# A change to a kernel

A Trainium2 kernel in raw Bass. Each change is traced through the code before it is run; then its result is given, and at the end why.

## The inputs

From the reference program:

~~~python
D_MODEL = 1024
BATCH = 1
SEQ = 512
DEPTH = 2
DEC_BATCH = 8
DEC_SEQ = 1
PAST_LEN = 512
PAGE_SIZE = 128
N_MIXERS = 2
N_HEADS = 16
HEAD_DIM = D_MODEL // N_HEADS
D_FF = 2816
CONV_WIDTH = 31
D_PLE = 256
Q_BLOCK = 128
RMS_EPS = 1e-6
LN_EPS = 1e-5
LOGIT_BIAS_INIT = -7.0
N_ATTN_LAYERS = (DEPTH + 1) // 2
N_CONV_LAYERS = DEPTH // 2
kernel_name = "stickbreaking_conformer_macaron_step"
~~~

The reference program's inputs, by name, type and shape:

~~~text
x_prompt: float32 [1, 512, 1024]
x_sample: float32 [8, 1, 1024]
cache_k: float32 [1, 40, 128, 16, 64]
cache_v: float32 [1, 40, 128, 16, 64]
state_conv: float32 [1, 8, 30, 1024]
page_table: int32 [8, 4]
p_prompt: float32 [2, 1, 512, 256]
p_sample: float32 [2, 8, 1, 256]
norm_ffn1: float32 [2, 1024]
ffn1_wg: float32 [2, 1024, 2816]
ffn1_wu: float32 [2, 1024, 2816]
ffn1_wd: float32 [2, 2816, 1024]
norm_mix: float32 [2, 1024]
attn_w_qkv: float32 [1, 1024, 3072]
attn_q_norm: float32 [1, 64]
attn_k_norm: float32 [1, 64]
attn_logit_bias: float32 [1, 16]
attn_w_o: float32 [1, 1024, 1024]
conv_w_in: float32 [1, 1024, 2048]
conv_w_dw: float32 [1, 31, 1024]
conv_b_dw: float32 [1, 1024]
conv_ln_g: float32 [1, 1024]
conv_ln_b: float32 [1, 1024]
conv_w_out: float32 [1, 1024, 1024]
norm_ffn2: float32 [2, 1024]
ffn2_wg: float32 [2, 1024, 2816]
ffn2_wu: float32 [2, 1024, 2816]
ffn2_wd: float32 [2, 2816, 1024]
norm_ple: float32 [2, 1024]
ple_w_gate: float32 [2, 1024, 1024]
ple_w_proj: float32 [2, 256, 1024]
~~~

## The kernel

This version passes the check below. Parts that the changes do not touch are left out, as marked.

~~~python
from collections import namedtuple
from contextlib import ExitStack
import concourse.bass as bass
from concourse import mybir
F32 = mybir.dt.float32
F32R = mybir.dt.float32r
BF16 = mybir.dt.bfloat16
I32 = mybir.dt.int32
ACT = mybir.ActivationFunctionType
ALU = mybir.AluOpType
AX = mybir.AxisListType
ds = bass.ds
P = 128
D = 1024
KD = D // P
# ... lines 16 to 18 left out
TP = 512
NT = TP // P
NS = 8
T = TP + NS
HALF = T // 2
# ... lines 24 to 33 left out
GW = TP + 4 * (GROUPS - 1)
DP = 256
KP = DP // P
EPS = 1e-6
# ... lines 38 to 51 stand in the diff
VECS = 11 * KD
def build(nc, io):
    ctx = ExitStack()
    with ctx:
        def sb(name, shape, dt=F32):
            return ctx.enter_context(nc.sbuf_tensor(name, shape, dt))
        def sem(name):
            return ctx.enter_context(nc.semaphore(name))
        x = sb("x", [P, KD, T])
        w_raw = sb("w_raw", [P, 2, SLAB])
        w_hi = sb("w_hi", [P, 2, KD * P], F32R)
        w_lo = sb("w_lo", [P, 2, KD * P], F32R)
        square = sb("square", [P, 2, T])
# ... lines 65 to 86 left out
        def phase_memory(start, *specs):
            with ExitStack() as stack:
                if start:
                    stack.enter_context(nc.sbuf_tensor(f"before_{specs[0][0]}", [P, start // 4], F32))
                return [stack.enter_context(nc.sbuf_tensor(n, s, d)) for n, s, d in specs]
        h_hi, h_lo = phase_memory(R1, ("h_hi", [P, KD, T], F32R), ("h_lo", [P, KD, T], F32R))
        x_tok, xs_tok, vec_rows, tap_rows, not_before, taps_j = phase_memory(
            RA, ("x_tok", [P, NT, D], F32), ("xs_tok", [NS, D], F32), ("vec_rows", [VECS, P], F32),
            ("tap_rows", [TAPS * KD // 2, 2, P], F32), ("not_before", [P, P], F32),
# ... lines 96 to 102 stand in the diff
            ("tap4", [P, 4, KD, GROUPS], F32), ("ident4", [P, Q], F32), ("diag_made", [P, 4, GROUPS, Q], F32))
        (o_hi, o_lo, k_f, sg_p, sg_m, a_t, kc, vc, zs, runs, aw) = phase_memory(
            RA, ("o_hi", [P, KD, T], F32R), ("o_lo", [P, KD, T], F32R), ("k_f", [P, T], F32),
# ... lines 106 to 108 left out
        q_all, = phase_memory(RA, ("q_all", [P, KD, T], F32))
        g_pad, g4, own_a, own_b = phase_memory(
            RA, ("g_pad", [P, 2, PAD + TP], F32), ("g4", [P, 2, 4, GW], F32), ("own_a", [P, 2, TP], F32), ("own_b", [P, 2, TP], F32))
        y, mean_4, diag4, st_rows, st = phase_memory(
# ... lines 113 to 119 left out
        ps = ctx.enter_context(nc.psum_tensor("ps", [P, 4, 2, 512], F32))
        s_gate2, s_up2 = s_all[:, 0:2, :], s_all[:, 2:4, :]
# ... lines 122 to 138 left out
        def slot(s):
            return ps[:, s, :, 0:HALF]
# ... lines 141 to 145 left out
        slab_used = sem("slab_used")
        evac = sem("evac")
        raw_in = [[sem(f"raw_in{c}{n}") for n in range(2)] for c in range(2)]
        s_sum_ok = sem("s_sum_ok")
        part_hi = sem("part_hi")
        part_lo = sem("part_lo")
        part_mm = sem("part_mm")
        kept_ok = sem("kept_ok")
# ... lines 154 to 159 stand in the diff
        h7_lo_ok = sem("h7_lo_ok")
        h_hi_ok = sem("h_hi_ok")
        h_lo_ok = sem("h_lo_ok")
        sq_ok = sem("sq_ok")
        acc_ok = sem("acc_ok")
        stat_mm = sem("stat_mm")
        log_ok = sem("log_ok")
        rms_ok = sem("rms_ok")
        act_fn = sem("act_fn")
        prod_ok = sem("prod_ok")
        a_hi_ok = sem("a_hi_ok")
        a_lo_ok = sem("a_lo_ok")
# ... lines 172 to 194 left out
        at = {}
        slab = tile = norm = hid = xt = fn = ht = 0
        for layer in range(2):
# ... lines 198 to 228 left out
        def load_slab(sp, n, j, src, kt):
            if not isinstance(n, int) or n:
                sp.wait_ge(slab_lo, n - 1)
            dst = w_raw[:, j, 0:kt * P].rearrange("p (k c) -> p k c", k=kt)
            sp.dma_start(dst, src).then_inc(slab_in[j], 16)
        def split_hi(act, n, half, j, cols=KD * P):
# ... lines 235 to 238 left out
        def split_lo(dve, n, j, cols=KD * P):
# ... lines 240 to 242 left out
        def products(pe, out, j, w0, kts, hi, lo, k0, first, last, wait_k=None, token_halves=(0, 1)):
# ... lines 244 to 253 left out
        def x_post_act(act, at_, layer, which, m, m2):
            xm = x[:, ds(m, 1), :].rearrange("p a t -> p (a t)")
# ... lines 256 to 267 left out
        def x_add_pool(pool, at_, m, m2, first=False):
            pool.wait_ge(sq_ok, at_["xt"] + m + 1)
            if first:
                if at_["norm"]:
                    pool.wait_ge(stat_mm, at_["norm"])
                pool.tensor_copy(sumsq[:, :], square[:, m2, :]).then_inc(acc_ok, 1)
            else:
                pool.wait_ge(acc_ok, at_["xt"] + m)
                pool.tensor_tensor(sumsq[:, :], sumsq[:, :], square[:, m2, :], ALU.add).then_inc(acc_ok, 1)
# ... lines 277 to 282 left out
        def stat_act(act, a, s=3):
            act.preload_act_table_set(LOG_EXP)
            act.wait_ge(stat_mm, a["norm"] + 1)
            act.activation(halves(log_ms[:, :]), slot(s), ACT.Ln, scale=1.0 / D, bias=eps[:, 0:1]).then_inc(log_ok, 1)
            act.wait_ge(log_ok, a["norm"] + 1)
            act.activation(rms[:, :], log_ms[:, :], ACT.Exp, scale=-0.5).then_inc(rms_ok, 1)
        def scaled(dve, out, s, n):
            dve.wait_ge(slab_used, n + 1)
            dve.tensor_tensor(halves(out), slot(s), halves(rms[:, :]), ALU.mult).then_inc(evac, 1)
        def add_to_x(dve, s, n, m, factor):
            dve.wait_ge(slab_used, n + 1)
            xm = x[:, ds(m, 1), :].rearrange("p a (b n) -> p (a b) n", b=2)
# ... lines 295 to 325 stand in the diff
        def before_of(fi):
            return at[("load", "mixout", "ple", "mixout")[fi], fi // 2 if fi != 2 else 0]
        def raw(c, n):
            return w_raw1[:, n * KD * P:(n + 1) * KD * P] if c else w_raw[:, n, 0:KD * P]
        def quarter(c, n, odd):
            return raw(c, n).rearrange("p (k o c) -> p k o c", o=2, c=P)[:, :, odd, :]
        def slot_of(hi, wx, r):
# ... lines 333 to 439 stand in the diff
        def mixed_act(act, fi, m):
            layer, second = divmod(fi, 2)
            b, st = before_of(fi), h_sum[fi]
            i, n = divmod(m, 2)
            xm = x[:, m, :]
# ... lines 445 to 465 left out
        def mixed_dve(dve, fi, m):
# ... lines 467 to 473 left out
            if n == 0:
                dve.tensor_tensor(st[:, 4, :], st[:, 1, :], st[:, 0, :], ALU.subtract).then_inc(h_sum_ok, 1)
                lo(1, 0, 1)
            else:
                dve.wait_ge(h_sum_ok, 16 * fi + 4 * i + 1)
                dve.tensor_tensor(st[:, 5, :], st[:, 3, :], st[:, 4, :], ALU.subtract).then_inc(h_sum_ok, 1)
                dve.tensor_tensor(st[:, 6, :], st[:, 3, :], st[:, 1, :], ALU.subtract).then_inc(h_sum_ok, 1)
                dve.wait_ge(h_sum_ok, 16 * fi + 4 * i + 2)
# ... lines 482 to 528 stand in the diff
                ahead(0, 1, 2, 3, 4, 5)
            else:
                mixed_act(act, fi, KD - 2)
                ahead(0, 1, 2, 3)
# ... lines 533 to 662 stand in the diff
                for k in ks:
                    if s == 0:
                        pe.wait_ge(h7_lo_ok, 12 * fi + 3 * k + (1, 2, 2, 3, 3, 3, 3)[ROW[p]])
                    for n, (a, h) in enumerate(((w[0], h7_hi), (w[0], h7_lo), (w[1], h7_hi))):
                        ins = pe.matmul(out, a[:, at_k[k]:at_k[k] + P], h[:, k, ROW[p], :],
# ... lines 668 to 735 stand in the diff
                        stat_pe(pe, up, 1)
        def mixout_sp(sp):
            for m in range(2, KD):
                load_slab(sp, at["mixout", 0]["slab"] + m, m % 2, slab_src(io["attn_w_o"][0], m), KD)
        def mixout_act(act):
            n0 = at["mixout", 0]["slab"]
# ... lines 742 to 750 left out
        L = at["load", 0]
        def load_sp(sp):
            sp.dma_start(x_tok[:, :, :], io["x_prompt"][0].rearrange("(n p) f -> p n f", p=P)).then_inc(first_in[0], 16)
            sp.dma_start(xs_tok[:, :], io["x_sample"].rearrange("b a f -> (b a) f")).then_inc(first_in[0], 16)
            for which, name in enumerate(NORMS):
                r = which * 2 * KD
                sp.dma_start(vec_rows[r:r + 2 * KD, :], io[name].rearrange("l (k p) -> (l k) p", p=P)).then_inc(first_in[1], 16)
            for c, name in enumerate(("conv_b_dw", "conv_ln_g", "conv_ln_b")):
                r = (8 + c) * KD
# ... lines 760 to 767 stand in the diff
                                 io[name].rearrange("a d -> d a")).then_inc(first_in[2], 16)
            sp.dma_start(bias[0:1, :], io["attn_logit_bias"]).then_inc(first_in[2], 16)
            sp.dma_start(pages[:, :], io["page_table"].rearrange("(a b) g -> a (b g)", a=1)).then_inc(first_in[3], 16)
        def keep_taps(sp):
            sp.wait_ge(taps_j_ok, 1)
            sp.dma_start(taps_rows[:, :], taps_j[:, :, :, :].rearrange("p j k i -> p (j k i)")).then_inc(taps_rows_in, 16)
        def load_p(sp, layer):
            sp.dma_start(p_tok[:, :, :], io["p_prompt"][layer, 0].rearrange("(n p) f -> p n f", p=P)).then_inc(p_in, 16)
            sp.dma_start(ps_tok[:, :], io["p_sample"][layer].rearrange("b a f -> (b a) f")).then_inc(p_in, 16)
# ... lines 777 to 900 left out
        TURNED = UNITS + 1
# ... lines 902 to 904 left out
        def bank(hp, use):
# ... lines 906 to 981 left out
        def attn_pe(pe):
            n0, t0 = M["slab"], M["tile"]
            def part(n, j, s, kts, wait_k=None):
# ... lines 985 to 1034 left out
            def bank_free(hp, use):
                r = USES * hp + use - 4
                if r < 0:
                    return
                hp_, use_ = divmod(r, USES)
                if use_ == OS and hp_ < 2:
                    return bank_free(hp, use - 4)
                if use_ < TURNED:
                    pe.wait_ge(sg_ok, UNITS * hp_ + min(use_, UNITS - 1) + 1)
                elif use_ < OS:
                    pe.wait_ge(at_ok, UNITS * hp_ + use_ - TURNED + 1)
                elif use_ == OS:
                    pe.wait_ge(os_lo_ok, hp_ - 1)
                else:
                    pe.wait_ge(o_lo_ok, hp_ + 1)
# ... lines 1050 to 1223 left out
            n0, t0 = at["mixout", 0]["slab"], at["mixout", 0]["tile"]
# ... lines 1225 to 1236 left out
        def attn_act(act, prev):
            n0, t0 = M["slab"], M["tile"]
# ... lines 1239 to 1318 left out
            def turned(hp, u):
# ... lines 1320 to 1322 left out
                src = bank(hp, TURNED + u).rearrange("p (s t) -> p s t", s=4)
                if u < 4:
                    hd, i, c = UNIT[u][0]
                    dst = a_t[:, hd, :, i - 1, :]
# ... lines 1327 to 1406 left out
            n0, t0 = M["slab"], M["tile"]
# ... lines 1408 to 1638 left out
            n0, t0 = C["slab"], C["tile"]
# ... lines 1640 to 1710 left out
            n0, t0 = CO["slab"], CO["tile"]
# ... lines 1712 to 1817 left out
            n0, t0 = C["slab"], C["tile"]
# ... lines 1819 to 1945 left out
        def diags_pool(pool):
            n0 = at["up1", 1]["slab"]
            pool.wait_ge(slab_used, n0)
            pool.wait_ge(taps_rows_in, 16)
            for j in range(4):
                pool.dma_start(tap4[j * Q:(j + 1) * Q, :, :, :].rearrange("p g k i -> p g (k i)"),
                               taps_rows.rearrange("(g c) (j r) -> j c g r", g=4, j=4)[j]).then_inc(tap4_in, 16)
            pool.tensor_tensor(ident4[:, :], ident[:, 0:Q], ident[:, Q:2 * Q], ALU.add).then_inc(ident4_ok, 1)
            for g in (2, 3):
                pool.wait_ge(ident4_ok, g - 1)
                pool.tensor_tensor(ident4[:, :], ident4[:, :], ident[:, g * Q:(g + 1) * Q], ALU.add).then_inc(ident4_ok, 1)
            pool.wait_ge(ident4_ok, 3)
            pool.wait_ge(tap4_in, 64)
        def diag_pool(pool, k):
            if k:
                pool.wait_ge(diag_rows_in, 16 * k)
            pool.tensor_tensor(diag_made[:, :, :, :], ident4[:, :].unsqueeze(1).unsqueeze(1).broadcast_to([P, 4, GROUPS, Q]),
                               tap4[:, :, k, :].unsqueeze(3).broadcast_to([P, 4, GROUPS, Q]), ALU.mult).then_inc(diag4_ok, 1)
            pool.wait_ge(diag4_ok, k + 1)
            pool.dma_start(diag_rows[k], diag_made[:, :, :, :].rearrange("p g i c -> p (g i c)")).then_inc(diag_rows_in, 16)
# ... lines 1966 to 2021 left out
            n0, t0 = a["slab"], a["tile"]
# ... lines 2023 to 2105 left out
            n0, t0 = a["slab"], a["tile"]
# ... lines 2107 to 2133 left out
        block = ctx.enter_context(nc.Block())
# ... lines 2135 to 2169 left out
        after = {}
        for layer in LAYERS:
# ... lines 2172 to 2226 left out
    arrays, io = {}, {}
# ... lines 2228 to 2230 left out
        io[name] = nc.dram_tensor(f"in_{name}", a.shape, _mybir.dt.from_np(a.dtype), kind="ExternalInput").ap()
    for name, shape in _OUTS:
        io[name] = nc.dram_tensor(f"out_{name}", shape, _mybir.dt.float32, kind="ExternalOutput").ap()
# ... lines 2234 to 2236 left out
~~~

## The check

Each version is built for the chip and then run in the instruction-level simulator with its race detector on. The run must end, and the outputs must be finite and agree with the reference within bounds. A version can fail by a data race, a semaphore race, a deadlock, NaN or inf, wrong values, a read of memory that it has not written, or a refusal by the build. The simulator fills memory that was never written with NaN and refuses most reads of bytes that still belong to an earlier tile. The race detector takes semaphore waits and drains, with what follows from them, as order. Queue order serves between TensorE's matmuls and transposes, except in the row-tile case below; on another engine it does not order a compute instruction's write after an earlier compute instruction's read, whatever the distance. It also counts as data races, when nothing orders them, two engines on one PSUM bank and 32-partition quadrant, reads included; two matmuls from different row tiles of one tiling mode into one bank and quadrant; and two Pool instructions in which different Q7 cores both read or both write the same 16 partitions, the cores being counted from each operand's start partition. A wait on an engine's compute instruction covers its earlier compute instructions. Most reads of SBUF or PSUM bytes last written under another tensor's name are refused, padding included.

## Change 1, to the kernel above

~~~diff
--- before.py
+++ after.py
@@ -38,14 +38,14 @@
 LN_EPS = 1e-5
 SLAB = KH * P
 BLK = KD // 2 * P
-PARTS = (4, 4, 3)
+PARTS = (1, 2, 2, 2, 2, 2)
 PAIRS = sum(PARTS)
-FP = 2 * max(PARTS)
+FP = 4 * max(PARTS)
 R1, RA = 0, 2 * KD * T * 4
 RH = RA + 2 * FP * T * 4
 RW = RH + 2 * 4 * 7 * HALF * 4
 RT = RW + 8 * HALF * 4
-Step = namedtuple("Step", "kind q ql part i k0 kt")
+Step = namedtuple("Step", "kind n q part i kt")
 LOG_EXP = "natural_log_exp_and_others"
 SIGMOIDS = "sigmoid_and_others"
 NORMS = ("norm_ffn1", "norm_mix", "norm_ffn2", "norm_ple")
@@ -96,7 +96,8 @@
             ("taps_j", [P, 4, KD, GROUPS], F32))
         s_act2, wx_hi, s_sum = phase_memory(
             R1, ("s_act2", [P, 2, T], F32), ("wx_hi", [P, 3, BLK], F32R), ("s_sum", [P, 4, BLK], F32))
-        wx_lo, = phase_memory(KD * T * 4 + 2 * T * 4, ("wx_lo", [P, 3, BLK], F32R))
+        wx_lo, wd_hi, wd_lo = phase_memory(
+            2 * T * 4 + 7 * BLK * 4, ("wx_lo", [P, 3, BLK], F32R), ("wd_hi", [P, KD * P], F32R), ("wd_lo", [P, KD * P], F32R))
         a_hi, a_lo = phase_memory(RA, ("a_hi", [P, FP, T], F32R), ("a_lo", [P, FP, T], F32R))
         h7_hi, h7_lo, w_raw1, tap4, ident4, diag_made = phase_memory(
             RH, ("h7_hi", [P, 4, 7, HALF], F32R), ("h7_lo", [P, 4, 7, HALF], F32R), ("w_raw1", [P, 8 * HALF], F32),
@@ -154,6 +155,10 @@
         block_ok = sem("block_ok")
         scaled_ok = sem("scaled_ok")
         x_part = sem("x_part")
+        down_in = sem("down_in")
+        last_in = [sem(f"last_in{n}") for n in range(KD // 2)]
+        down_hi = sem("down_hi")
+        down_lo = sem("down_lo")
         h_in_ok = sem("h_in_ok")
         h_sum_ok = sem("h_sum_ok")
         h7_hi_ok = sem("h7_hi_ok")
@@ -295,31 +300,44 @@
             dve.scalar_tensor_tensor(xm, slot(s), factor, xm, ALU.mult, ALU.add).then_inc(evac, 1)
         def slab_src(w, m, k0=0, kt=KD):
             return w.rearrange("(k p) f -> p k f", p=P)[:, k0:k0 + kt, ds(m * P, P)]
+        FIRST = [sum(PARTS[:part]) for part in range(len(PARTS))]
+        LAST = len(PARTS) - 1
         PLAN = []
+        n_down = 0
         for part, pairs in enumerate(PARTS):
-            first = sum(PARTS[:part])
-            for ql in range(pairs):
-                for kind in ("gate", "up"):
-                    PLAN.append(Step(kind, first + ql, ql, part, 0, 0, KD))
-            for i in range(KD // 2):
-                PLAN.append(Step("down", first + pairs - 1, pairs - 1, part, i, 2 * first, 2 * pairs))
+            for t in range(2 * pairs):
+                q = FIRST[part] + t // 2
+                PLAN.append(Step(("gate", "up")[t % 2], 2 * q + t % 2, q, part, 0, KD))
+                if part:
+                    PLAN.append(Step("down", n_down, 0, part - 1, t, 2 * PARTS[part - 1]))
+                    n_down += 1
+        for i in range(KD // 2):
+            PLAN.append(Step("down", n_down, 0, LAST, i, 2 * PARTS[LAST]))
+            n_down += 1
         STEPS = len(PLAN)
-        LAST = len(PARTS) - 1
-        def counted(up, down):
-            n, at_step = 0, []
-            for st in PLAN:
-                at_step.append(n)
-                n += down if st.kind == "down" else up
-            at_step.append(n)
-            return lambda fi, s: fi * n + at_step[s]
-        part_at = counted(7, 2)
-        split_at = counted(6, 2)
-        sum_at = counted(4, 0)
-        kept_at = counted(3, 0)
-        block_at = counted(5, 0)
-        scale_at = counted(1, 0)
-        def x_part_at(fi, s):
-            return fi * KD * LAST + 2 * sum(st.kind == "down" and st.part < LAST for st in PLAN[:s])
+        UPS = [s for s, st in enumerate(PLAN) if st.kind != "down"]
+        DOWNS = [s for s, st in enumerate(PLAN) if st.kind == "down"]
+        KEPT_DOWNS = len(DOWNS) - KD // 2
+        def part_at(fi, s):
+            return sum(2 if st.kind == "down" else 7 for st in PLAN) * fi + sum(2 if st.kind == "down" else 7 for st in PLAN[:s])
+        def up_mm(fi, u, p):
+            return part_at(fi, UPS[u]) + p
+        def down_mm(fi, d, n):
+            return part_at(fi, DOWNS[d]) + n
+        def split_at(fi, u):
+            return 6 * (len(UPS) * fi + u)
+        def sum_at(fi, u):
+            return 4 * (len(UPS) * fi + u)
+        def kept_at(fi, u):
+            return 3 * (len(UPS) * fi + u)
+        def block_at(fi, u):
+            return 5 * (len(UPS) * fi + u)
+        def scale_at(fi, u):
+            return len(UPS) * fi + u
+        def down_at(fi, d):
+            return len(DOWNS) * fi + d
+        def x_part_at(fi, d):
+            return 2 * (KEPT_DOWNS * fi + d)
         def ffn_of(fi):
             layer, second = divmod(fi, 2)
             return layer, at[f"up{second + 1}", layer], at[f"down{second + 1}", layer]
@@ -333,107 +351,111 @@
             if r in (1, 2, 3):
                 return wx[:, r - 1, :]
             return (hi[:, 0, :], hi[:, 1, 0:BLK], hi[:, 1, BLK:])[(0, 4, 5).index(r)]
-        def down_slot(hi, wx, st, n):
-            if st.i == 1 and n == 0:
-                return wx[:, 0:2, :].rearrange("p b c -> p (b c)")[:, 0:st.kt * P]
-            return hi[:, n, 0:st.kt * P]
-        def split_source(s, r):
-            st = PLAN[s]
-            if st.kind == "down":
-                return raw(s % 2, r)[:, 0:st.kt * P]
+        def split_source(u, r):
             if r in (1, 2, 3, 5):
                 return s_sum[:, (1, 2, 3, 5).index(r), :]
-            return quarter(s % 2, 1, 1) if r == 4 else raw(s % 2, 0)
-        def split_target(hi, wx, s, r):
-            if PLAN[s].kind == "down":
-                return down_slot(hi, wx, PLAN[s], r)
+            return quarter(u % 2, 1, 1) if r == 4 else raw(u % 2, 0)
+        def split_target(hi, wx, r):
             out = slot_of(hi, wx, r)
             return out.rearrange("p (k c) -> p k c", c=P) if r == 4 else out
-        def bank_of(s, n):
-            half, b = divmod(n, 2)
-            return ps[:, 2 * (1 - s % 2) + half, b, 0:HALF]
+        def down_raw(st):
+            cols = 2 * st.kt * P
+            return raw(*divmod(st.i, 2))[:, 0:cols] if st.part == LAST else square[:, :, :].rearrange("p b t -> p (b t)")[:, 0:cols]
+        def down_slot(w, wd, st):
+            return (w[:, st.i % 2, :] if st.part == LAST else wd[:, :])[:, 0:2 * st.kt * P]
+        def bank_of(n):
+            return ps[:, 2 + n // 2, n % 2, 0:HALF]
+        def down_bank(st, n):
+            return slot((2 if st.part == LAST and st.i % 2 == 0 else 0) + n)
         def block_of(st, n):
             c = (s_gate2 if st.kind == "gate" else s_up2)
             return c[:, n // 2, n % 2 * HALF:(n % 2 + 1) * HALF]
+        def hidden_at(st):
+            ql = FP // 2 * (st.part % 2) + 2 * (st.q - FIRST[st.part])
+            return slice(ql, ql + 2)
+        def hidden_k(st, k):
+            return FP // 2 * (st.part % 2) + k
         BANK = (0, 1, 2, 3, 0, 1, 2)
         ROW = (0, 1, 3, 5, 4, 6, 2)
         READY = (1, 1, 2, 3, 4, 5, 6)
         def raw_free(sp, fi, n):
-            sp.wait_ge(part_lo, split_at(fi, STEPS - 2) + 1 + n)
+            sp.wait_ge(down_lo, down_at(fi, len(DOWNS) - 4 + n) + 1)
         def hi_free(act, fi, n):
-            act.wait_ge(part_mm, part_at(fi, STEPS - 1) + 1 + n)
-        def ffn_load(sp, fi, s):
+            act.wait_ge(part_mm, down_mm(fi, len(DOWNS) - 2 + n, 2))
+        def up_load(sp, fi, u):
             layer, second = divmod(fi, 2)
-            st, c = PLAN[s], s % 2
+            st, c = PLAN[UPS[u]], u % 2
             n_in, n_mix = at[f"up{second + 1}", layer]["slab"], at["mixout", layer]["slab"]
             for n in range(2):
-                if s == 0 and fi:
+                if u == 0 and fi:
                     sp.wait_ge(slab_lo, n_in - 1 + n)
-                elif s == 1 and fi == 2:
+                elif u == 1 and fi == 2:
                     sp.wait_ge(h7_lo_ok, 12 * fi + 12)
-                elif s == 1 and fi:
+                elif u == 1 and fi:
                     sp.wait_ge(slab_used, n_mix + 1)
-                elif s > 1 and PLAN[s - 2].kind == "down":
-                    sp.wait_ge(part_lo, split_at(fi, s - 2) + 1 + n)
-                elif s > 1:
-                    sp.wait_ge(part_lo, split_at(fi, s - 2) + 5)
-                    sp.wait_ge(s_sum_ok, sum_at(fi, s - 2) + 4)
-                if st.kind == "down":
-                    w = io[f"ffn{second + 1}_wd"][layer]
-                    src = w.rearrange("(k p) f -> p k f", p=P)[:, st.k0:st.k0 + st.kt, (2 * st.i + n) * P:(2 * st.i + n + 1) * P]
-                    dst = raw(c, n)[:, 0:st.kt * P].rearrange("p (k c) -> p k c", k=st.kt)
-                    sp.dma_start(dst, src).then_inc(raw_in[c][n], 16)
-                else:
-                    w = io[f"ffn{second + 1}_w{st.kind[0]}"][layer]
-                    f = 2 * st.q + n
-                    sp.dma_start(raw(c, n).rearrange("p (k c) -> p k c", k=KD), slab_src(w, f)).then_inc(raw_in[c][n], 16)
-        def raw_at(fi, s):
-            return 16 * ((STEPS * fi + s) // 2 + 1)
+                elif u > 1:
+                    sp.wait_ge(part_lo, split_at(fi, u - 2) + 5)
+                    sp.wait_ge(s_sum_ok, sum_at(fi, u - 2) + 4)
+                w = io[f"ffn{second + 1}_w{st.kind[0]}"][layer]
+                sp.dma_start(raw(c, n).rearrange("p (k c) -> p k c", k=KD), slab_src(w, 2 * st.q + n)).then_inc(raw_in[c][n], 16)
+        def raw_at(fi, u):
+            return 16 * ((len(UPS) * fi + u) // 2 + 1)
+        def down_load(sp, fi, d):
+            layer, second = divmod(fi, 2)
+            st = PLAN[DOWNS[d]]
+            if st.part == LAST:
+                u = len(UPS) - 2 + st.i // 2
+                sp.wait_ge(part_lo, split_at(fi, u) + 5)
+                sp.wait_ge(s_sum_ok, sum_at(fi, u) + 4)
+            elif d:
+                sp.wait_ge(down_lo, down_at(fi, d))
+            else:
+                sp.wait_ge(acc_ok, before_of(fi)["xt"] + KD)
+            w = io[f"ffn{second + 1}_wd"][layer].rearrange("(k p) f -> p k f", p=P)
+            k0 = 2 * FIRST[st.part]
+            sp.dma_start(down_raw(st).rearrange("p (k c) -> p k c", k=st.kt),
+                         w[:, k0:k0 + st.kt, 2 * st.i * P:(2 * st.i + 2) * P]).then_inc(last_in[st.i] if st.part == LAST else down_in, 16)
         def ffn_sp(sp, fi):
-            for s in range(STEPS):
-                if fi or s > 1:
-                    ffn_load(sp, fi, s)
-                elif s == 1:
-                    keep_taps(sp)
-        def sums_pool(pool, fi, s):
-            st, n = PLAN[s], sum_at(fi, s)
-            a11, a12, a21, a22 = (quarter(s % 2, b, o) for b in range(2) for o in range(2))
+            if fi:
+                up_load(sp, fi, 0)
+                up_load(sp, fi, 1)
+            else:
+                keep_taps(sp)
+            down_load(sp, fi, 0)
+            up_load(sp, fi, 2)
+            d = 1
+            for u in range(1, len(UPS)):
+                if u + 2 < len(UPS):
+                    up_load(sp, fi, u + 2)
+                if UPS[u] + 1 < STEPS and PLAN[UPS[u] + 1].part < LAST and PLAN[UPS[u] + 1].kind == "down" and d < KEPT_DOWNS:
+                    down_load(sp, fi, d)
+                    d += 1
+            for d in range(KEPT_DOWNS, len(DOWNS)):
+                down_load(sp, fi, d)
+        def sums_dve(dve, fi, u, first, last):
+            a11, a12, a21, a22 = (quarter(u % 2, b, o) for b in range(2) for o in range(2))
             s1, s3, s2, s4 = (s_sum[:, b, :].rearrange("p (k c) -> p k c", c=P) for b in range(4))
-            ups = [t for t in range(s) if PLAN[t].kind != "down"]
-            pool.wait_ge(raw_in[s % 2][0], raw_at(fi, s))
-            pool.wait_ge(raw_in[s % 2][1], raw_at(fi, s))
-            if not ups and fi:
-                pool.wait_ge(slab_used, at["up1", 1]["slab"] if fi == 2 else at["mixout", fi // 2]["slab"])
-            def free(r):
-                if ups:
-                    pool.wait_ge(part_lo, split_at(fi, ups[-1]) + r)
-            free(2)
-            pool.tensor_tensor(s1, a21, a22, ALU.add).then_inc(s_sum_ok, 1)
-            free(3)
-            pool.tensor_tensor(s3, a11, a21, ALU.subtract).then_inc(s_sum_ok, 1)
-            free(4)
-            pool.wait_ge(s_sum_ok, n + 1)
-            pool.tensor_tensor(s2, s1, a11, ALU.subtract).then_inc(s_sum_ok, 1)
-            free(6)
-            pool.wait_ge(s_sum_ok, n + 3)
-            pool.tensor_tensor(s4, a12, s2, ALU.subtract).then_inc(s_sum_ok, 1)
+            for b, (out, one, two, op) in list(enumerate(((s1, a21, a22, ALU.add), (s3, a11, a21, ALU.subtract),
+                                                          (s2, s1, a11, ALU.subtract), (s4, a12, s2, ALU.subtract))))[first:last]:
+                if b == 0:
+                    dve.wait_ge(raw_in[u % 2][0], raw_at(fi, u))
+                    dve.wait_ge(raw_in[u % 2][1], raw_at(fi, u))
+                    if u:
+                        dve.wait_ge(part_lo, split_at(fi, u - 1) + 6)
+                    elif fi:
+                        dve.wait_ge(slab_used, at["up1", 1]["slab"] if fi == 2 else at["mixout", fi // 2]["slab"])
+                elif b > 1:
+                    dve.wait_ge(s_sum_ok, sum_at(fi, u) + (1, 3)[b - 2])
+                dve.tensor_tensor(out, one, two, op).then_inc(s_sum_ok, 1)
         def ffn_pool(pool, fi):
             _, _, down = ffn_of(fi)
             b = before_of(fi)
-            early = KD if fi == 2 else KD - 2
-            for m in range(early):
+            for m in range(KD):
                 x_add_pool(pool, b, m, m % 2, m == 0)
-            sums_pool(pool, fi, 0)
-            for m in range(early, KD):
-                x_add_pool(pool, b, m, m % 2)
-            for s in range(1, STEPS):
-                if PLAN[s].kind != "down":
-                    sums_pool(pool, fi, s)
-                if fi == 2 and s == 1:
-                    diags_pool(pool)
-                if fi == 2 and s % 2 and 0 < s // 2 <= KD:
-                    diag_pool(pool, s // 2 - 1)
             if fi == 2:
+                diags_pool(pool)
+                for k in range(KD):
+                    diag_pool(pool, k)
                 pool.wait_ge(diag_rows_in, 16 * KD)
             for m in range(KD):
                 x_add_pool(pool, down, m, m % 2, m == 0)
@@ -482,47 +504,54 @@
                 dve.tensor_tensor(st[:, 7, :], st[:, 2, :], st[:, 5, :], ALU.subtract).then_inc(h_sum_ok, 1)
                 lo(2, 1, 3)
                 lo(3, 3, 7)
-        def part_hi_act(act, fi, s, r):
-            st, prev = PLAN[s], PLAN[s - 1] if s else None
-            c = s % 2
-            down = st.kind == "down"
-            if down or r in (0, 4):
-                act.wait_ge(raw_in[c][r if down else r // 4], raw_at(fi, s))
+        def up_hi(act, fi, u, r):
+            if r in (0, 4):
+                act.wait_ge(raw_in[u % 2][r // 4], raw_at(fi, u))
             else:
-                act.wait_ge(s_sum_ok, sum_at(fi, s) + (1, 2, 3, 5).index(r) + 1)
+                act.wait_ge(s_sum_ok, sum_at(fi, u) + (1, 2, 3, 5).index(r) + 1)
             n_in = ffn_of(fi)[1]["slab"]
-            if prev is None:
-                if r in (0, 4) and n_in:
-                    act.wait_ge(slab_used, n_in - 1 + r // 4)
-            elif prev.kind != "down":
-                act.wait_ge(part_mm, part_at(fi, s - 1) + ((2, 7)[r] if down else r + 2))
-            elif down:
-                act.wait_ge(part_mm, part_at(fi, s - 1) + (2 if r else int(st.i == 3)))
+            if u:
+                act.wait_ge(part_mm, up_mm(fi, u - 1, r + 2))
+            elif r in (0, 4) and n_in:
+                act.wait_ge(slab_used, n_in - 1 + r // 4)
+            act.activation(split_target(w_hi, wx_hi, r), split_source(u, r), ACT.Copy).then_inc(part_hi, 1)
+        def up_lo(dve, fi, u, r):
+            dve.wait_ge(part_hi, split_at(fi, u) + r + 1)
+            dve.tensor_tensor(split_target(w_lo, wx_lo, r), split_source(u, r), split_target(w_hi, wx_hi, r).bitcast(F32),
+                              ALU.subtract).then_inc(part_lo, 1)
+        def down_hi_act(act, fi, d):
+            st = PLAN[DOWNS[d]]
+            if st.part == LAST:
+                act.wait_ge(last_in[st.i], 16 * fi + 16)
             else:
-                act.wait_ge(part_mm, part_at(fi, s - 1) + (1, 0, 0, 0, 2, 2)[r])
-            act.activation(split_target(w_hi, wx_hi, s, r), split_source(s, r), ACT.Copy).then_inc(part_hi, 1)
-        def part_lo_dve(dve, fi, s, r):
-            dve.wait_ge(part_hi, split_at(fi, s) + r + 1)
-            dve.tensor_tensor(split_target(w_lo, wx_lo, s, r), split_source(s, r), split_target(w_hi, wx_hi, s, r).bitcast(F32),
-                              ALU.subtract).then_inc(part_lo, 1)
+                act.wait_ge(down_in, 16 * (KEPT_DOWNS * fi + d + 1))
+            if st.part == LAST and st.i < 2:
+                act.wait_ge(part_mm, up_mm(fi, len(UPS) - 1, 7 if st.i else 2))
+            elif st.part == LAST:
+                act.wait_ge(part_mm, down_mm(fi, d - 2, 2))
+            elif d:
+                act.wait_ge(part_mm, down_mm(fi, d - 1, 2))
+            act.activation(down_slot(w_hi, wd_hi, st), down_raw(st), ACT.Copy).then_inc(down_hi, 1)
+        def down_lo_dve(dve, fi, d):
+            st = PLAN[DOWNS[d]]
+            dve.wait_ge(down_hi, down_at(fi, d) + 1)
+            dve.tensor_tensor(down_slot(w_lo, wd_lo, st), down_raw(st), down_slot(w_hi, wd_hi, st).bitcast(F32),
+                              ALU.subtract).then_inc(down_lo, 1)
         def ffn_act(act, fi):
             layer, second = divmod(fi, 2)
             _, up, down = ffn_of(fi)
-            def kept(s, p, n):
-                act.wait_ge(part_mm, part_at(fi, s) + p)
-                act.activation(block_of(PLAN[s], n), bank_of(s, BANK[p - 1]), ACT.Copy).then_inc(kept_ok, 1)
-            def silu(q, s):
-                act.wait_ge(scaled_ok, scale_at(fi, s) + 1)
-                if q:
-                    act.wait_ge(prod_ok, up["hid"] + q)
+            def kept(st, p, n):
+                act.wait_ge(part_mm, up_mm(fi, st.n, p))
+                act.activation(block_of(st, n), bank_of(BANK[p - 1]), ACT.Copy).then_inc(kept_ok, 1)
+            def silu(st):
+                act.wait_ge(scaled_ok, scale_at(fi, st.n))
+                if st.q:
+                    act.wait_ge(prod_ok, up["hid"] + st.q)
                 act.activation(s_act2[:, :, :], s_gate2, ACT.Silu).then_inc(act_fn, 1)
-            def hidden_hi(st):
-                act.wait_ge(prod_ok, up["hid"] + st.q + 1)
-                act.activation(a_hi[:, 2 * st.ql:2 * st.ql + 2, :], s_up2, ACT.Copy).then_inc(a_hi_ok, 1)
-            def ahead(s, *parts):
+            def ahead(u, *parts):
                 for r in parts:
-                    if s < STEPS and (PLAN[s].kind != "down" or r < 2):
-                        part_hi_act(act, fi, s, r)
+                    if u < len(UPS):
+                        up_hi(act, fi, u, r)
             ahead(0, 0)
             if fi == 2:
                 mixed_act(act, fi, KD - 1)
@@ -533,130 +562,139 @@
                 mixed_act(act, fi, KD - 1)
                 ahead(0, 4, 5)
             for s, st in enumerate(PLAN):
-                down_next = s + 1 < STEPS and PLAN[s + 1].kind == "down"
+                u, final = st.n, st.kind != "down" and st.n == len(UPS) - 1
                 if st.kind != "down":
+                    behind = PLAN[s + 1] if PLAN[s + 1].kind == "down" else None
                     if s == 0:
                         act.wait_ge(h7_lo_ok, 12 * fi + 12)
-                    if st.kind == "up" and st.q:
+                    if st.kind == "up" and s > 1:
+                        silu(st)
                         act.wait_ge(a_lo_ok, up["hid"] + st.q)
-                    kept(s, 1, 0)
-                    ahead(s + 1, 0)
-                    if st.kind == "up":
-                        silu(st.q, s - 1)
-                    kept(s, 3, 3)
-                    if not down_next:
-                        ahead(s + 1, 1)
-                    if st.kind == "gate" and st.ql:
-                        hidden_hi(PLAN[s - 1])
-                    if not down_next:
-                        ahead(s + 1, 2)
-                    kept(s, 5, 1)
-                    if not down_next:
-                        ahead(s + 1, 3, 4)
+                    kept(st, 1, 0)
+                    if behind:
+                        down_hi_act(act, fi, behind.n)
+                    if s == 1:
+                        silu(st)
+                    ahead(u + 1, 0)
+                    if final:
+                        down_hi_act(act, fi, KEPT_DOWNS)
+                    kept(st, 3, 3)
+                    ahead(u + 1, 1, 2)
+                    kept(st, 5, 1)
+                    ahead(u + 1, 3, 4)
                     if s == 0:
                         stat_act(act, up, 1)
-                    ahead(s + 1, *((1,) if down_next else (5,)))
-                else:
-                    if st.i == 0:
-                        hidden_hi(PLAN[s - 1])
-                    if st.part == LAST and st.i:
+                    ahead(u + 1, 5)
+                    if final:
+                        down_hi_act(act, fi, KEPT_DOWNS + 1)
+                    if st.kind == "up":
+                        act.wait_ge(prod_ok, up["hid"] + st.q + 1)
+                        act.activation(a_hi[:, hidden_at(st), :], s_up2, ACT.Copy).then_inc(a_hi_ok, 1)
+                elif st.part == LAST:
+                    if st.i:
                         x_post_act(act, down, layer, 2 * second + 1, 2 * st.i - 1, 1)
-                    ahead(s + 1, 0)
-                    if st.part == LAST and st.i < 3:
+                    if st.i < 3:
                         x_post_act(act, down, layer, 2 * second + 1, 2 * st.i, 0)
-                    ahead(s + 1, 1)
-                    if not down_next:
-                        ahead(s + 1, 2, 3, 4, 5)
+                    if st.i < 2:
+                        down_hi_act(act, fi, st.n + 2)
         def down_add(dve, a, m):
             fi = [f for f in range(4) if ffn_of(f)[2] is a][0]
-            ffn_add(dve, fi, STEPS - KD // 2 + m // 2, m % 2)
-        def ffn_add(dve, fi, s, n):
-            st = PLAN[s]
-            dve.wait_ge(part_mm, part_at(fi, s) + n + 1)
+            ffn_add(dve, fi, PLAN[DOWNS[KEPT_DOWNS + m // 2]], m % 2)
+        def ffn_add(dve, fi, st, n):
+            dve.wait_ge(part_mm, down_mm(fi, st.n, n + 1))
             xm = halves(x[:, 2 * st.i + n, :])
-            dve.scalar_tensor_tensor(xm, slot(2 * (1 - s % 2) + n), 0.5, xm, ALU.mult, ALU.add).then_inc(
+            dve.scalar_tensor_tensor(xm, down_bank(st, n), 0.5, xm, ALU.mult, ALU.add).then_inc(
                 evac if st.part == LAST else x_part, 1)
         def ffn_dve(dve, fi):
             layer, second = divmod(fi, 2)
             _, up, down = ffn_of(fi)
             b = before_of(fi)
-            def ahead(s, *parts):
+            def ahead(u, *parts):
                 for r in parts:
-                    if s < STEPS and (PLAN[s].kind != "down" or r < 2):
-                        part_lo_dve(dve, fi, s, r)
-            def block(s, p, n, bank, other):
-                dve.wait_ge(part_mm, part_at(fi, s) + p)
-                dve.tensor_tensor(block_of(PLAN[s], n), bank_of(s, bank), block_of(PLAN[s], other), ALU.add).then_inc(block_ok, 1)
-            def whole_block(s):
-                st = PLAN[s]
+                    if u < len(UPS):
+                        up_lo(dve, fi, u, r)
+            def sums(u, first, last):
+                if u < len(UPS):
+                    sums_dve(dve, fi, u, first, last)
+            def block(st, p, n, bank, other):
+                dve.wait_ge(part_mm, up_mm(fi, st.n, p))
+                dve.tensor_tensor(block_of(st, n), bank_of(bank), block_of(st, other), ALU.add).then_inc(block_ok, 1)
+            def whole_block(st):
                 c = s_gate2 if st.kind == "gate" else s_up2
-                if s == 0:
+                if st.n == 0:
                     dve.wait_ge(rms_ok, up["norm"] + 1)
-                dve.wait_ge(block_ok, block_at(fi, s) + 5)
+                dve.wait_ge(block_ok, block_at(fi, st.n) + 5)
                 dve.tensor_tensor(c, c, rms[:, :].unsqueeze(1).broadcast_to([P, 2, T]), ALU.mult).then_inc(scaled_ok, 1)
                 if st.kind == "up":
-                    dve.wait_ge(scaled_ok, scale_at(fi, s) + 1)
+                    dve.wait_ge(scaled_ok, scale_at(fi, st.n) + 1)
                     dve.wait_ge(act_fn, up["fn"] + st.q + 1)
                     dve.tensor_tensor(s_up2, s_act2[:, :, :], s_up2, ALU.mult).then_inc(prod_ok, 1)
             def hidden_lo(st):
                 dve.wait_ge(a_hi_ok, up["hid"] + st.q + 1)
-                dve.tensor_tensor(a_lo[:, 2 * st.ql:2 * st.ql + 2, :], s_up2,
-                                  a_hi[:, 2 * st.ql:2 * st.ql + 2, :].bitcast(F32), ALU.subtract).then_inc(a_lo_ok, 1)
+                dve.tensor_tensor(a_lo[:, hidden_at(st), :], s_up2, a_hi[:, hidden_at(st), :].bitcast(F32),
+                                  ALU.subtract).then_inc(a_lo_ok, 1)
             def x_added(m):
                 if fi in (1, 3):
                     add_to_x(dve, m % 2, b["slab"] + m, m, 1.0)
             if fi == 2:
                 ahead(0, 0)
                 mixed_dve(dve, fi, KD - 1)
+                sums(0, 0, 4)
                 ahead(0, 1, 2, 3, 4, 5)
             else:
                 x_added(KD - 2)
                 ahead(0, 0)
                 mixed_dve(dve, fi, KD - 2)
+                sums(0, 0, 4)
                 ahead(0, 1, 2, 3)
                 x_added(KD - 1)
                 mixed_dve(dve, fi, KD - 1)
                 ahead(0, 4, 5)
             for s, st in enumerate(PLAN):
-                down_next = s + 1 < STEPS and PLAN[s + 1].kind == "down"
+                u, final = st.n, st.kind != "down" and st.n == len(UPS) - 1
+                if s and PLAN[s - 1].kind == "down" and PLAN[s - 1].part < LAST:
+                    ffn_add(dve, fi, PLAN[s - 1], 1)
                 if st.kind != "down":
-                    dve.wait_ge(kept_ok, kept_at(fi, s) + 1)
-                    block(s, 2, 0, 1, 0)
-                    ahead(s + 1, 0)
-                    if st.kind == "gate" and st.ql:
-                        hidden_lo(PLAN[s - 1])
-                    if not down_next:
-                        ahead(s + 1, 1, 2)
-                    dve.wait_ge(kept_ok, kept_at(fi, s) + 3)
-                    block(s, 5, 2, 3, 1)
-                    dve.wait_ge(block_ok, block_at(fi, s) + 2)
+                    behind = PLAN[s + 1] if PLAN[s + 1].kind == "down" else None
+                    sums(u + 1, 0, 2)
+                    if behind:
+                        down_lo_dve(dve, fi, behind.n)
+                    dve.wait_ge(kept_ok, kept_at(fi, u) + 1)
+                    block(st, 2, 0, 1, 0)
+                    ahead(u + 1, 0)
+                    if final:
+                        down_lo_dve(dve, fi, KEPT_DOWNS)
+                    sums(u + 1, 2, 4)
+                    ahead(u + 1, 1, 2)
+                    dve.wait_ge(kept_ok, kept_at(fi, u) + 3)
+                    block(st, 5, 2, 3, 1)
+                    dve.wait_ge(block_ok, block_at(fi, u) + 2)
                     dve.tensor_tensor(block_of(st, 3), block_of(st, 2), block_of(st, 3), ALU.add).then_inc(block_ok, 1)
-                    if not down_next:
-                        ahead(s + 1, 3)
-                    block(s, 6, 2, 1, 2)
-                    if not down_next:
-                        ahead(s + 1, 4)
-                    block(s, 7, 1, 2, 1)
-                    whole_block(s)
-                    ahead(s + 1, *((1,) if down_next else (5,)))
-                else:
-                    if st.i == 0:
-                        hidden_lo(PLAN[s - 1])
-                    if st.part == LAST and st.i:
+                    ahead(u + 1, 3)
+                    block(st, 6, 2, 1, 2)
+                    ahead(u + 1, 4)
+                    block(st, 7, 1, 2, 1)
+                    whole_block(st)
+                    ahead(u + 1, 5)
+                    if behind:
+                        ffn_add(dve, fi, behind, 0)
+                    if final:
+                        down_lo_dve(dve, fi, KEPT_DOWNS + 1)
+                    if st.kind == "up":
+                        hidden_lo(st)
+                elif st.part == LAST:
+                    if st.i:
                         x_post_dve(dve, down, layer, 2 * second + 1, 2 * st.i - 1)
-                    ffn_add(dve, fi, s, 0)
-                    ahead(s + 1, 0)
-                    if not down_next:
-                        ahead(s + 1, 1, 2, 3)
-                    if st.part == LAST and st.i < 3:
+                    ffn_add(dve, fi, st, 0)
+                    if st.i < 3:
                         x_post_dve(dve, down, layer, 2 * second + 1, 2 * st.i)
-                    if st.part < LAST or st.i < 3:
-                        ffn_add(dve, fi, s, 1)
-                    ahead(s + 1, *((1,) if down_next else (4, 5)))
+                        ffn_add(dve, fi, st, 1)
+                    if st.i < 2:
+                        down_lo_dve(dve, fi, st.n + 2)
         def ffn_pe(pe, fi):
             _, up, down = ffn_of(fi)
             def product(s, p, ks, start=True, stop=True):
-                out = bank_of(s, BANK[p])
+                out = bank_of(BANK[p])
                 r = (0, 0, 1, 2, 3, 4, 5)[p]
                 w = [slot_of(hi, wx, r) for hi, wx in ((w_hi, wx_hi), (w_lo, wx_lo))]
                 at_k = [(2 * k + p if p < 2 else k) * P for k in range(KD // 2)]
@@ -668,68 +706,75 @@
                                         start=start and p < 4 and k == 0 and n == 0 or start and p == 5 and k == 0 and n == 0,
                                         stop=k == KD // 2 - 1 and n == 2 and p not in (0, 2), skip_group_check=p in (0, 2, 4, 6))
                 return ins
-            def banks_free(s):
+            def weights_ready(u, p):
+                pe.wait_ge(part_lo, split_at(fi, u) + READY[p])
+            def bank_free(u, p):
+                if p == 0:
+                    pe.wait_ge(kept_ok, kept_at(fi, u - 1) + 3)
+                elif p < 4:
+                    pe.wait_ge(block_ok, block_at(fi, u - 1) + (4, 5, 2)[p - 1])
+            def down_part(st, n, ks):
+                w = [down_slot(hi, wd, st) for hi, wd in ((w_hi, wd_hi), (w_lo, wd_lo))]
+                for k in ks:
+                    c = (2 * k + n) * P
+                    for j, (a, h) in enumerate(((w[0], a_hi), (w[0], a_lo), (w[1], a_hi))):
+                        for b in range(2):
+                            ins = pe.matmul(down_bank(st, n)[:, b, :], a[:, c:c + P],
+                                            h[:, hidden_k(st, k), b * HALF:(b + 1) * HALF], start=k == 0 and j == 0,
+                                            stop=k == st.kt - 1 and j == 2)
+                return ins
+            def down(st):
+                d = st.n
+                if d == 0:
+                    pe.wait_ge(evac, up["tile"])
+                    pe.wait_ge(rms_ok, up["norm"] + 1)
+                elif st.part < LAST:
+                    pe.wait_ge(x_part, x_part_at(fi, d))
+                elif st.i == 0:
+                    pe.wait_ge(block_ok, block_at(fi, len(UPS)))
+                elif st.i == 1:
+                    pe.wait_ge(x_part, x_part_at(fi, KEPT_DOWNS))
+                else:
+                    pe.wait_ge(evac, down_tile + 2 * st.i - 2)
+                pe.wait_ge(down_lo, down_at(fi, d) + 1)
+                last_q = FIRST[st.part] + PARTS[st.part] - 1
+                if st.part == LAST and st.i == 0:
+                    pe.wait_ge(a_lo_ok, up["hid"] + last_q)
+                    for n in range(2):
+                        down_part(st, n, range(st.kt - 2))
+                    pe.wait_ge(a_lo_ok, up["hid"] + last_q + 1)
+                    for n in range(2):
+                        down_part(st, n, range(st.kt - 2, st.kt)).then_inc(part_mm, 1)
+                else:
+                    if st.i == 0:
+                        pe.wait_ge(a_lo_ok, up["hid"] + last_q + 1)
+                    for n in range(2):
+                        down_part(st, n, range(st.kt)).then_inc(part_mm, 1)
+            down_tile = ffn_of(fi)[2]["tile"]
+            for s, st in enumerate(PLAN):
+                if st.kind == "down":
+                    down(st)
+                    continue
                 if s == 0:
                     if fi == 0:
                         pe.wait_ge(vec_ok, 4)
                     elif fi == 3:
                         pe.wait_ge(evac, at["mixout", 1]["tile"] + 4)
-                elif s == 1:
-                    pe.wait_ge(evac, up["tile"])
-                elif PLAN[s - 2].kind == "down":
-                    pe.wait_ge(x_part, x_part_at(fi, s - 2) + 2)
-                else:
-                    pe.wait_ge(block_ok, block_at(fi, s - 2) + 5)
-            def weights_ready(s, p):
-                pe.wait_ge(part_lo, split_at(fi, s) + READY[p])
-            def down_part(s, n, ks):
-                st = PLAN[s]
-                w = [down_slot(hi, wx, st, n) for hi, wx in ((w_hi, wx_hi), (w_lo, wx_lo))]
-                pe.wait_ge(part_lo, split_at(fi, s) + n + 1)
-                for k in ks:
-                    for j, (a, h) in enumerate(((w[0], a_hi), (w[0], a_lo), (w[1], a_hi))):
-                        for b in range(2):
-                            ins = pe.matmul(slot(2 * (1 - s % 2) + n)[:, b, :], a[:, k * P:(k + 1) * P],
-                                            h[:, k, b * HALF:(b + 1) * HALF], start=k == 0 and j == 0,
-                                            stop=k == st.kt - 1 and j == 2)
-                return ins
-            for s, st in enumerate(PLAN):
-                if st.kind == "down":
-                    prev = PLAN[s - 2]
-                    if prev.kind != "down":
-                        pe.wait_ge(block_ok, block_at(fi, s - 2) + 5)
-                    elif st.part < LAST:
-                        pe.wait_ge(x_part, x_part_at(fi, s - 2) + 2)
-                    else:
-                        pe.wait_ge(evac, down["tile"] + 2 * st.i - 2)
-                    if st.i == 0:
-                        pe.wait_ge(a_lo_ok, up["hid"] + st.q)
-                        for n in range(2):
-                            down_part(s, n, range(st.kt - 2))
-                        pe.wait_ge(a_lo_ok, up["hid"] + st.q + 1)
-                        for n in range(2):
-                            down_part(s, n, range(st.kt - 2, st.kt)).then_inc(part_mm, 1)
-                    else:
-                        for n in range(2):
-                            down_part(s, n, range(st.kt)).then_inc(part_mm, 1)
-                    continue
-                banks_free(s)
-                if s == 0:
                     for p in range(4):
-                        weights_ready(s, p)
+                        weights_ready(st.n, p)
                         product(s, p, range(KD // 2 - 1))
                     for p in range(4):
                         product(s, p, range(KD // 2 - 1, KD // 2)).then_inc(part_mm, 1)
                 for p in range(4 if s == 0 else 0, 7):
-                    weights_ready(s, p)
-                    if s == 1 and p == 2:
-                        pe.wait_ge(rms_ok, up["norm"] + 1)
+                    weights_ready(st.n, p)
+                    if s:
+                        bank_free(st.n, p)
                     if p == 4:
-                        pe.wait_ge(kept_ok, kept_at(fi, s) + 1)
+                        pe.wait_ge(kept_ok, kept_at(fi, st.n) + 1)
                     if p == 5:
-                        pe.wait_ge(block_ok, block_at(fi, s) + 1)
+                        pe.wait_ge(block_ok, block_at(fi, st.n) + 1)
                     if p == 6:
-                        pe.wait_ge(kept_ok, kept_at(fi, s) + 2)
+                        pe.wait_ge(kept_ok, kept_at(fi, st.n) + 2)
                     product(s, p, range(KD // 2)).then_inc(part_mm, 1)
                     if s == 0 and p == 5:
                         pe.wait_ge(evac, up["tile"])
@@ -760,8 +805,8 @@
                 sp.dma_start(vec_rows[r:r + KD, :], io[name][0].rearrange("(k p) -> k p", p=P)).then_inc(first_in[1], 16)
             sp.dma_start(tap_rows[:, :, :], io["conv_w_dw"][0].rearrange("w (k p) -> (w k) p", p=P).rearrange(
                 "(a r) p -> r a p", a=2)).then_inc(first_in[1], 16)
-            ffn_load(sp, 0, 0)
-            ffn_load(sp, 0, 1)
+            up_load(sp, 0, 0)
+            up_load(sp, 0, 1)
             for half in range(2):
                 for c, name in enumerate(("attn_q_norm", "attn_k_norm")):
                     sp.dma_start(qk_gain[half * HD:(half + 1) * HD, c:c + 1],
~~~

### Trace

Step 1. Inventory, in diff order.
- PARTS becomes six parts. FP = 4·max. Step fields change.
- wx_lo moves; wd_hi and wd_lo are new.
- Seven semaphores: down_in, last_in[0..3], down_hi, down_lo.
- PLAN places each part's downs among the next part's ups, and the count functions change.
- Ups use PSUM slots 2 and 3. Kept downs use slots 0 and 1; last downs alternate.
- Kept down weights land in `square`, last ones in raw buffers. raw_free and hi_free change.
- Sums move from Pool to DVE, and diags_pool runs earlier.
- ACT, DVE and PE loops are rewritten; load_sp calls up_load.

Step 2. Memory. T=520, HALF=260, BLK=512. FP = 4·2 = 8, as 2·4 was, so RA=33280 and RH stand. s_act2 takes 4160 bytes, wx_hi ends at 10304, s_sum at 18496. wx_lo starts at 4160+14336=18496 and ends at 24640; wd_hi ends at 28736, wd_lo at 32832, below 33280. `square` has 1040 columns and needs 2·4·128=1024. w_raw1 has 2080 and needs 2048. All fit.

Step 3. PLAN. Ups number 22 (n=2q+t%2). Parts 1 to 5 each carry four downs of the part before, d=0..19, and the last four are d=20..23. The first down follows u=2 and d=19 follows u=21. KEPT_DOWNS=20. part_at totals 154+48=202 per FFN, matching PE: seven increments per up, two per down. kt is 2 for part 0, else 4; `k0 = 2 * FIRST[st.part]` reaches 18+4=22 blocks = 2816 rows.

Step 4. Do the SP loads deadlock? Order is up 0, 1, down 0, up 2, up 3, up 4, down 1, up 5, down 2 and so on. down 0 waits acc_ok xt+8, which Pool now reaches without needing sums. down 1 waits down_lo of d0, issued by DVE in step u=2; that step needs raw 3 and down 0, both earlier on SP. Step u=3 needs raw 4 and down 1, also earlier. Last: up 21, down 18, then down 19, making 20 kept loads. d=20,21 wait for u=20's raw reads and d=22,23 for u=21's; raw(0,·) belongs to even u and raw(1,·) to odd. No cycle.

Step 5. Sums on DVE. Could s_sum be overwritten while still read? The first sum of u+1 waits `split_at(fi, u - 1) + 6` in its own numbering, so all six low splits of the current up are complete, each behind its ACT split. The third and fourth sums wait counts 1 and 3. ACT's r=1,2,3,5 wait counts 1,2,3,4, in the order s1,s3,s2,s4. up_load waits +5 (r=0 and r=4 read raw) and all four sums. At u=0 the slab_used wait that Pool had is kept.

Step 6. Up banks, now reused by every up. Bank 0's last reader is kept 3, and p=0 waits kept+3. Bank 1's is block 4, bank 2's block 5, bank 3's block 2; `(4, 5, 2)[p - 1]` matches. Within an up, p=4, 5 and 6 keep waits kept+1, block+1, kept+2. With these waits ACT and DVE never meet PE unordered on a bank here.

Step 7. Down banks. d=0 waits evac and rms_ok, so the statistic in slot 1 has been read. Later kept downs wait x_part 2·(20fi+d), both adds of the one before. d=20 enters slots 2 and 3 after block_at(22), which covers kept 3 through DVE's wait. d=21 waits all x_part. d=22 waits evac+2 and d=23 evac+4, matching slots 2,3 and 0,1.

Step 8. Weights. wd_hi of d waits down_mm(d-1, 2). d=0 has no such wait, but ACT has already waited this FFN's matmul in kept, and PE finishes in order, so h_lo's readers are done. d=20 writes w_hi half 0 after up 21 count 2 (products 0 and 1 used it); d=21 writes half 1 after count 7. d=22 and 23 wait on d=20 and 21. The low halves inherit this through down_hi.

Step 9. `square`. Does the DMA hit unread squares? `acc_ok, before_of(fi)["xt"] + KD` follows Pool's last read. Afterwards x_post_act for m=0 needs ffn_add's evac, and DVE's read of square for d=19 precedes that add; ACT's own read precedes down_lo. Each column is rewritten before Pool reads it, under the same name.

Step 10. Hidden buffers. Slots are 4·(part%2)+2·(q-FIRST); reads use 4·(part%2)+k. Part p+2 reuses part p's half at its t=1, whereas part p's fourth down precedes part p+2 on PE. ACT waits a later part_mm first. For d=20, a_lo_ok hid+10 covers q=9 (k=0,1) and +11 covers q=10. silu waits 2q+1 scaled counts and the previous prod_ok; s_up2 is rewritten after a_lo_ok. Rewriting s_gate2 after silu is ordered by prod_ok, which follows act_fn.

Step 11. Cross-engine cycle at an up with a down behind. Late in the step DVE does ffn_add(behind, 0), needing PE down d, which needs down_lo(d) (earlier in the step) and a_lo of the preceding part (earlier steps). At the final up, DVE's add for d=19 comes before down_lo(21) and hidden_lo, and PE runs d=19 without either. ACT issues high splits 19, 20, 21, and DVE low 19, 20, 21. Then 22 and 23 follow i=0 and i=1 on both. Same order, no cycle.

Step 12. Exit waits. raw_free counts d=20+n, the users of w_raw halves 0 and 1. hi_free waits both groups of d=22+n, the last users of w_hi halves. down_add picks DOWNS[20+m//2]. In ffn_pe the local `def down` hides the `down` unpacked from ffn_of, but down_tile comes from ffn_of again.

Step 13. Diags. Pool formerly reached diags_pool after waiting raw_in of u=1, which implied h7_lo_ok 36 at fi=2. That order is gone. tap4 starts at RT, beyond w_raw1. up_load(1) at fi=2 waits h7_lo_ok, which suggests h_sum[2], whose indices reach 7 and so fill 8·HALF, lies exactly in w_raw1's bytes and below tap4. Its placement is left out. slab_used and all eight acc_ok still precede. Nothing printed shows a conflict.

Step 14. In fi=0 keep_taps reads taps_j in RA. Later SP loads still follow it and DVE still waits on those. By the listed sizes its bytes fall in a_lo slots 2 and 3, first rewritten at q=4 now, later than before.

Step 15. Weighing. No race, cycle or wrong index came out of the printed lines. The riskiest new access is the down-weight DMA into `square`, closed by `sp.wait_ge(acc_ok, before_of(fi)["xt"] + KD)` and the down_lo chain. What remains is the earlier diag writes over an unseen placement. The forecast is a pass.

Verdict before the run: it passes the check (chance of passing: 81 in 100).

### Result

The version passed the check. It also gave the right result on a Trainium2 chip.

## Why change 1 passed

A near version failed with a semaphore race:

~~~text
SemaphoreRace: Activation (I-3075) waits for semaphore $118 down_in >= 320, which can be met by SP (I-233) (incremented it to 320) and also by SP (I-245) (incremented it to 384): on hardware the wait may pass after either.
~~~

From that version to this one:

~~~diff
--- before.py
+++ after.py
@@ -157,4 +157,5 @@
         x_part = sem("x_part")
         down_in = sem("down_in")
+        last_in = [sem(f"last_in{n}") for n in range(KD // 2)]
         down_hi = sem("down_hi")
         down_lo = sem("down_lo")
@@ -414,5 +415,5 @@
             k0 = 2 * FIRST[st.part]
             sp.dma_start(down_raw(st).rearrange("p (k c) -> p k c", k=st.kt),
-                         w[:, k0:k0 + st.kt, 2 * st.i * P:(2 * st.i + 2) * P]).then_inc(down_in, 16)
+                         w[:, k0:k0 + st.kt, 2 * st.i * P:(2 * st.i + 2) * P]).then_inc(last_in[st.i] if st.part == LAST else down_in, 16)
         def ffn_sp(sp, fi):
             if fi:
@@ -521,5 +522,8 @@
         def down_hi_act(act, fi, d):
             st = PLAN[DOWNS[d]]
-            act.wait_ge(down_in, 16 * (down_at(fi, d) + 1))
+            if st.part == LAST:
+                act.wait_ge(last_in[st.i], 16 * fi + 16)
+            else:
+                act.wait_ge(down_in, 16 * (KEPT_DOWNS * fi + d + 1))
             if st.part == LAST and st.i < 2:
                 act.wait_ge(part_mm, up_mm(fi, len(UPS) - 1, 7 if st.i else 2))
~~~

The easiest place to break was the completion count of the down-weight loads. Kept loads are chained: `sp.wait_ge(down_lo, down_at(fi, d))` issues load d only after the split of load d-1, whose ACT copy had already waited on `down_in`. So no two `down_in` loads are in flight together within an FFN.

The four last loads have no such chain. They wait only for `part_lo` and `s_sum_ok` of up 20 or 21, so they can be in flight with load 19 and with each other.

In the near version all of them incremented `down_in`. ACT's wait for load 19 of the first FFN is 16·(19+1) = 320, and load 23 brings the count to 16·24 = 384; these are the two values in the message. Increments from later loads could fill the count before load 19 had landed.

Here `last_in[st.i] if st.part == LAST else down_in` gives each last load its own semaphore, with one increment of 16 per FFN and the wait `16 * fi + 16`. Kept loads are counted by `16 * (KEPT_DOWNS * fi + d + 1)`, which leaves the last four out.

The rule is in the message and in the Trainium skill's page on DMA: DMAs in flight together must not share a semaphore when a wait counts only some of them.

The trace in hindsight. Steps 6 to 10 close the bank, weight and hidden-buffer risks with numbers that recount correctly. Step 4 comes nearest to the real risk: it states that d=20,21 wait for `u=20's raw reads`, so they are not chained to load 19. It asks only about deadlock, though. No step tests whether a wait on `down_in` or `last_in` can be met by another load; step 1 merely lists them. The pass was therefore forecast without closing the race that the near version met. Step 13 rests on the left-out placement of `h_sum`; the result settles that doubt for the tested run, and the correct chip result agrees.

To carry over. When a change adds DMA loads, list for each semaphore which loads can be in flight together, and check, for each wait that counts only some of them, that the loads it leaves out are ordered after that wait or after the increments it counts, or else have separate semaphores.
